# Attention scores as 64-row matmul pairs over plain hi/lo tiles, with a new head order in the sliding-window branch

A Trainium2 kernel in Tile, reviewed for correctness before it was run.

## The reference

~~~python
import math
import jax, jax.numpy as jnp
from jax import lax
import numpy as np
D_MODEL = 1024
BATCH = 1
SEQ = 1024
DEPTH = 1
DA_HEADS = 4
DA_HEAD_DIM = 64
DA_Q_BLOCK = 128
SW_HEADS = 8
SW_KV_HEADS = 2
SW_HEAD_DIM = 64
SW_WINDOW = 128
D_FF = 2816
CONV_WIDTH = 3
EPS = 1e-6
NEG_INF = -1e30
N_BRANCHES = 2
DA_QK_WIDTH = DA_HEADS * 2 * DA_HEAD_DIM
DA_V_WIDTH = DA_HEADS * 2 * DA_HEAD_DIM
SW_Q_WIDTH = SW_HEADS * SW_HEAD_DIM
SW_KV_WIDTH = SW_KV_HEADS * SW_HEAD_DIM
IN_SPLITS = (DA_QK_WIDTH, DA_QK_WIDTH, DA_V_WIDTH, SW_Q_WIDTH, SW_KV_WIDTH, SW_KV_WIDTH, D_MODEL, D_MODEL)
IN_COLS = 3 * DA_QK_WIDTH + SW_Q_WIDTH + 2 * SW_KV_WIDTH + N_BRANCHES * D_MODEL
kernel_name = "hybrid_diffattn_swa_sinks_convffn"
def rmsnorm(x, w):
    xf = x.astype(jnp.float32)
    y = xf * lax.rsqrt(jnp.mean(xf * xf, axis=-1, keepdims=True) + EPS)
    return (y * w.astype(jnp.float32)).astype(x.dtype)
def alibi_slopes(n_heads):
    h = jnp.arange(1, n_heads + 1, dtype=jnp.float32)
    return jnp.exp2(-8.0 * h / n_heads)
def split_cols(proj):
    idx = []
    acc = 0
    for w in IN_SPLITS[:-1]:
        acc += w
        idx.append(acc)
    return jnp.split(proj, idx, axis=-1)
def diff_attention(q, k, v, lam, lam_init, subln_w):
    B, S, _ = q.shape
    H, d = DA_HEADS, DA_HEAD_DIM
    nb = S // DA_Q_BLOCK
    q = q.reshape(B, S, H, 2, d)
    k = k.reshape(B, S, H, 2, d)
    v = v.reshape(B, S, H, 2 * d)
    slopes = alibi_slopes(H)
    qb = jnp.moveaxis(q.reshape(B, nb, DA_Q_BLOCK, H, 2, d), 1, 0)
    key_pos = jnp.arange(S)
    scale = d ** -0.5
    def block(args):
        q_blk, i = args
        s = jnp.einsum('bqhcd,bshcd->bhcqs', q_blk, k, preferred_element_type=jnp.float32) * scale
        q_pos = i * DA_Q_BLOCK + jnp.arange(DA_Q_BLOCK)
        dist = q_pos[:, None] - key_pos[None, :]
        logits = s - slopes[:, None, None, None] * dist.astype(jnp.float32)
        logits = jnp.where(dist >= 0, logits, NEG_INF)
        p = jax.nn.softmax(logits, axis=-1)
        a = p[:, :, 0] - lam * p[:, :, 1]
        return jnp.einsum('bhqs,bshe->bqhe', a.astype(v.dtype), v)
    o = lax.map(block, (qb, jnp.arange(nb)))
    o = jnp.moveaxis(o, 0, 1).reshape(B, S, H, 2 * d)
    o = rmsnorm(o, subln_w) * (1.0 - lam_init)
    return o.reshape(B, S, H * 2 * d)
def sliding_window_attention(q, k, v, sinks):
    B, S, _ = q.shape
    W, KVH, d = SW_WINDOW, SW_KV_HEADS, SW_HEAD_DIM
    G = SW_HEADS // KVH
    nb = S // W
    qb = q.reshape(B, nb, W, KVH, G, d)
    def windows(t):
        tb = t.reshape(B, nb, W, KVH, d)
        tpad = jnp.concatenate([jnp.zeros_like(tb[:, :1]), tb], axis=1)
        return jnp.concatenate([tpad[:, :-1], tpad[:, 1:]], axis=2)
    kw, vw = windows(k), windows(v)
    s = jnp.einsum('bnqkgd,bnskd->bnkgqs', qb, kw, preferred_element_type=jnp.float32) * (d ** -0.5)
    q_loc = jnp.arange(W) + W
    k_loc = jnp.arange(2 * W)
    dist = q_loc[:, None] - k_loc[None, :]
    key_abs = jnp.arange(nb)[:, None] * W + k_loc[None, :] - W
    valid = ((dist >= 0) & (dist < W))[None, :, :] & (key_abs >= 0)[:, None, :]
    slopes = alibi_slopes(SW_HEADS).reshape(KVH, G)
    logits = s - slopes[:, :, None, None] * dist.astype(jnp.float32)
    logits = jnp.where(valid[None, :, None, None], logits, NEG_INF)
    sink = jnp.broadcast_to(sinks.astype(jnp.float32).reshape(KVH, G, 1, 1), logits.shape[:-1] + (1,))
    p = jax.nn.softmax(jnp.concatenate([logits, sink], axis=-1), axis=-1)[..., :-1]
    o = jnp.einsum('bnkgqs,bnskd->bnqkgd', p.astype(v.dtype), vw)
    return o.reshape(B, S, KVH * G * d)
def conv_ffn(xn, w_up, conv_w, conv_b, w_down):
    S = xn.shape[1]
    u = xn @ w_up
    upad = jnp.pad(u, ((0, 0), (CONV_WIDTH - 1, 0), (0, 0)))
    c = conv_b
    for j in range(CONV_WIDTH):
        c = c + upad[:, j:j + S] * conv_w[j]
    gate, val = jnp.split(c, 2, axis=-1)
    return (jax.nn.silu(gate) * val) @ w_down
def setup_inputs(seed: int = 0) -> dict:
    key = jax.random.key(seed)
    ks = jax.random.split(key, 18)
    f32 = jnp.float32
    nrm = lambda k, shape, s: jax.random.normal(k, shape, f32) * s
    return {
        "x": nrm(ks[0], (BATCH, SEQ, D_MODEL), 1.0),
        "norm_mix_w": 1.0 + nrm(ks[1], (DEPTH, D_MODEL), 0.02),
        "w_in": nrm(ks[2], (DEPTH, D_MODEL, IN_COLS), D_MODEL ** -0.5),
        "lambda_q1": nrm(ks[3], (DEPTH, DA_HEAD_DIM), 0.1),
        "lambda_k1": nrm(ks[4], (DEPTH, DA_HEAD_DIM), 0.1),
        "lambda_q2": nrm(ks[5], (DEPTH, DA_HEAD_DIM), 0.1),
        "lambda_k2": nrm(ks[6], (DEPTH, DA_HEAD_DIM), 0.1),
        "subln_w": 1.0 + nrm(ks[7], (DEPTH, 2 * DA_HEAD_DIM), 0.02),
        "sinks": nrm(ks[8], (DEPTH, SW_HEADS), 0.5),
        "w_br_da": nrm(ks[9], (DEPTH, DA_V_WIDTH, D_MODEL), DA_V_WIDTH ** -0.5),
        "w_br_sw": nrm(ks[10], (DEPTH, SW_Q_WIDTH, D_MODEL), SW_Q_WIDTH ** -0.5),
        "w_mix_out": nrm(ks[11], (DEPTH, D_MODEL, D_MODEL), D_MODEL ** -0.5),
        "norm_ffn_w": 1.0 + nrm(ks[12], (DEPTH, D_MODEL), 0.02),
        "w_up": nrm(ks[13], (DEPTH, D_MODEL, 2 * D_FF), D_MODEL ** -0.5),
        "conv_w": nrm(ks[14], (DEPTH, CONV_WIDTH, 2 * D_FF), CONV_WIDTH ** -0.5),
        "conv_b": nrm(ks[15], (DEPTH, 2 * D_FF), 0.02),
        "w_down": nrm(ks[16], (DEPTH, D_FF, D_MODEL), D_FF ** -0.5),
        "norm_final_w": 1.0 + nrm(ks[17], (D_MODEL,), 0.02),
    }
def reference(x, norm_mix_w, w_in, lambda_q1, lambda_k1, lambda_q2, lambda_k2, subln_w, sinks,
              w_br_da, w_br_sw, w_mix_out, norm_ffn_w, w_up, conv_w, conv_b, w_down, norm_final_w):
    for l in range(DEPTH):
        lam_init = 0.8 - 0.6 * math.exp(-0.3 * l)
        xn = rmsnorm(x, norm_mix_w[l])
        proj = xn @ w_in[l]
        da_q, da_k, da_v, sw_q, sw_k, sw_v, g_da, g_sw = split_cols(proj)
        lam = (jnp.exp(jnp.sum(lambda_q1[l].astype(jnp.float32) * lambda_k1[l].astype(jnp.float32)))
               - jnp.exp(jnp.sum(lambda_q2[l].astype(jnp.float32) * lambda_k2[l].astype(jnp.float32)))
               + lam_init)
        y_da = diff_attention(da_q, da_k, da_v, lam, lam_init, subln_w[l])
        y_sw = sliding_window_attention(sw_q, sw_k, sw_v, sinks[l])
        merged = jax.nn.sigmoid(g_da) * (y_da @ w_br_da[l]) + jax.nn.sigmoid(g_sw) * (y_sw @ w_br_sw[l])
        x = x + merged @ w_mix_out[l]
        xn = rmsnorm(x, norm_ffn_w[l])
        x = x + conv_ffn(xn, w_up[l], conv_w[l], conv_b[l], w_down[l])
    return rmsnorm(x, norm_final_w)
_drawn_inputs = setup_inputs
def setup_inputs(seed=0):
    import zlib
    import numpy as np
    out = dict(_drawn_inputs(seed))
    spreads = {}
    factors = {'norm_mix_w': 3.219,
     'lambda_q1': 4.548,
     'lambda_k1': 3.298,
     'lambda_q2': 64.0,
     'subln_w': 6.116,
     'sinks': 32.133,
     'norm_ffn_w': 4.194,
     'conv_b': 4.136,
     'norm_final_w': 8.241}
    for name, (base, spread) in spreads.items():
        noise = np.random.default_rng([zlib.crc32(name.encode()), seed]).standard_normal(out[name].shape)
        drawn = base * np.exp(spread * noise) if base else spread * noise
        out[name] = __import__('jax').numpy.asarray(drawn.astype(out[name].dtype))
    for name, factor in factors.items():
        out[name] = (out[name] * factor).astype(out[name].dtype)
    return out
~~~

## The kernel before

This version passed the check below.

Parts that the change does not touch are left out, as marked.

~~~python
import math
from contextlib import ExitStack, nullcontext
import numpy as np
import concourse.bass as bass
import concourse.tile as tile
from concourse import mybir
from concourse.masks import make_identity
F32 = mybir.dt.float32
F32R = mybir.dt.float32r
AF = mybir.ActivationFunctionType
ALU = mybir.AluOpType
PSUM = bass.MemoryType.PSUM
DRAM = bass.MemoryType.DRAM
P = 128
D = 1024
T = 1024
KC = D // P
NB = T // P
H2 = 512
DFF = 2816
NF = DFF // P
EPS = 1e-6
RAW = 3
HP, HPB, HR = 7, 13, 11
STORE = (1, 6)
DEFER = (2, 4)
HK = NF // 2
CUTS = ((0, 6), (6, 11))
LPAD, RPAD = 480, 480
LAM_INIT = 0.2
STAGES = ("P1", "P2", "P5", "P6", "P3", "P7", "P4")
HALVES = ((2,), (0, 0, 0, 0, 1, 0, 1, 0), (0, 0, 0, 0, 1, 0, 1, 0), (0, 0, 0, 0, 1, 0, 1, 0), (0, 0, 0, 1, 1, 0, 1, 0), (1, 0, 1, 0, 1, 0, 1, 0), (0, 0, 1, 0, 1, 0, 1, 0), (4,))
NEGMASK = 1e30
C_NM, C_NF, C_NO, C_CB, C_CW, C_SUB, C_QS, C_SINK, C_LAM = 0, 8, 16, 24, 68, 200, 201, 205, 213
NVEC = C_LAM + 256
class Trunk:
    def __init__(self, tc, ins, out):
        self.tc, self.nc = tc, tc.nc
        (self.xT, self.w_in, self.w_br, self.w_mix, self.w_up, self.w_dn,
         self.vecs_d, self.bias_d) = ins
        self.out = out
        self.uid = 0
        self.stores = []
        self.uw = None
        self.front = None
        self.hs, self.defer, self.late = {}, [], []
    def name(self, s):
        self.uid += 1
        return f"{s}_{self.uid}"
    def tl(self, pool, shape, tag, dt=F32, **kw):
        return pool.tile(shape, dt, tag=tag, name=self.name(tag), **kw)
    def next_w(self, n=2):
        self.ahead(n)
        return self.wq.pop(0)
    def ahead(self, n):
        while len(self.wq) < n and self.wsrc and (self.wsrc[0][1] != "pair" or self.uw):
            src, nk, *eng = self.wsrc.pop(0)
            if nk == "pair":
                first, skip = eng or (False, 0)
                self.wq.append(self.split_pair(*self.sum_pair(src, first), skip))
            else:
                self.wq.append(self.load_w(src, nk, *eng))
        for i in range(min(2, len(self.wsrc)) if self.deep else 0):
            if len(self.wsrc[i]) == 2:
                self.wsrc[i] += None, None, self.load_raw(*self.wsrc[i])
    def sums_of(self):
        nc, d = self.nc, self.sd
        row = lambda m, r: self.w_dn[m].rearrange("p k c -> p (k c)")[:, r * HK * P:(r + 1) * HK * P]
        copy = lambda n, src: lambda m: nc.sync.dma_start(d[n][m], src(m))
        add = lambda n, o, r: lambda m: nc.gpsimd.dma_start(d[n][m], row(m + o, r), accum_op=ALU.add)
        for step in (copy("P5", lambda m: row(m + 4, 0)), copy("P7", lambda m: row(m + 4, 0)), add("P5", 4, 1), add("P7", 0, 0),
# ... lines 72 to 75 left out
    def sum_pair(self, src, first=False, idle=None):
        nc = self.nc
        g = self.tl(self.wp, [P, 2, 4, P], "raw", bufs=RAW)
        nc.sync.dma_start(g.rearrange("p a k c -> p (a k) c"), src[0])
        v = self.tl(self.wp, [P, 2, 4, P], "raw", bufs=RAW) if first and not idle else self.tl(self.uw, [P, 2, 4, P], idle or "rv", bufs=2)
        self.sync = nc.sync.dma_start(v.rearrange("p a k c -> p (a k) c"), src[1]).ins
        sa, sb = (self.tl(self.sfp[0], [P, 2, 4, P], self.sfp[1]) for _ in range(2))
        tt = nc.gpsimd.tensor_tensor
# ... lines 84 to 86 left out
        self.sum = tt(sb[:, 1], g[:, 1], sa[:, 1], ALU.subtract).ins
        return g, v, sa, sb
    def split_pair(self, g, v, sa, sb, skip=0, end=4):
        nc = self.nc
        ops = {}
        for pool, h, l, src, names in ((self.wp, "wh", "wl", g, ("A11", "A12")), (self.uw, "sh", "sl", sa, ("S1", "S2")),
# ... lines 93 to 98 left out
            if src is g:
                self.front = cast.ins, low.ins
            for i, name in enumerate(names):
                ops[name] = hi[:, i], lo[:, i]
        return ops
    def load_raw(self, src, nk):
        raw = self.tl(self.wp, [P, nk, P], "raw", bufs=RAW)
        self.nc.sync.dma_start(raw.rearrange("p (m k) c -> p m k c", m=src.shape[1]) if len(src.shape) == 4 else raw, src)
        return raw
    def load_w(self, src, nk=KC, eng=None, pool=None, raw=None):
        nc = self.nc
# ... lines 110 to 115 left out
        self.lo = (eng or nc.vector).tensor_tensor(wl, raw, wh.bitcast(F32), ALU.subtract)
        return wh, wl
    def mm3_both(self, ps, w, act, kcs=range(KC), late=(), o=0):
        kcs = list(kcs)
# ... lines 120 to 124 left out
    def mm3(self, ps, w, act, half, kcs=range(KC), first=True, last=True, o=0):
        nc = self.nc
        wh, wl = w
        kcs = list(kcs)
        for n, kc in enumerate(kcs):
            ah, al = act(kc, half)
            nc.tensor.matmul(ps, wh[:, kc + o, :], ah, start=first and n == 0, stop=False)
            nc.tensor.matmul(ps, wh[:, kc + o, :], al, start=False, stop=False)
            nc.tensor.matmul(ps, wl[:, kc + o, :], ah, start=False, stop=last and n == len(kcs) - 1)
    def col_sums(self, ps, sqs, n, c0):
        for b in range(n):
            for k, sq in enumerate(sqs):
                self.nc.tensor.matmul(ps[:, c0 + b:c0 + b + 1], sq[:, b * P:(b + 1) * P], self.ones,
                                      start=k == 0, stop=k == len(sqs) - 1)
    def rstd_cols(self, ssq_ps, n, width):
# ... lines 140 to 143 left out
        self.pow = nc.gpsimd.tensor_tensor(rs[:, :n], ms[:, :n], self.mhalf[:, :n], ALU.pow)
        return rs
    def spread(self, ps, rs, b0, n=4):
        for b in range(n):
            self.nc.tensor.transpose(ps[:, b * P:(b + 1) * P], rs[:, b0 + b:b0 + b + 1].to_broadcast([P, P]), self.ident)
    def run(self):
        nc, tc = self.nc, self.tc
        with ExitStack() as ctx:
            for side, n in (("left", LPAD), ("right", RPAD)):
                pad = ctx.enter_context(tc.tile_pool(name=f"pad_{side}", bufs=1, side=side))
                pad.tile([P, n // 4], F32, name=f"pad_{side}_t")
            self.cp = ctx.enter_context(tc.tile_pool(name="cp", bufs=1))
            self.st = ctx.enter_context(tc.tile_pool(name="st", bufs=4))
            self.dp = ctx.enter_context(tc.tile_pool(name="dp", bufs=1, space=DRAM))
            self.ident = self.cp.tile([P, P], F32, name="ident")
            make_identity(nc, self.ident)
            self.ones = self.cp.tile([P, 1], F32, name="ones")
            nc.gpsimd.memset(self.ones, 1.0)
            self.mhalf = self.cp.tile([P, 8], F32, name="mhalf")
            nc.gpsimd.memset(self.mhalf, -0.5)
            self.vecs = self.cp.tile([P, NVEC], F32, name="vecs")
            warm = self.cp.tile([P, 1], F32, name="warm")
            nc.scalar.dma_start(self.vecs[:, C_NM:C_NM + KC], self.vecs_d[:, C_NM:C_NM + KC])
            self.warm = lambda: nc.scalar.activation(warm, self.ones, AF.Exp)
            self.rstd = self.cp.tile([P, T], F32, name="rstd")
            self.gd = self.dp.tile([16, P, T], F32, name="gd")
            self.x2d = self.dp.tile([8, P, T], F32, name="x2d")
            self.hd = self.dp.tile([NF, P, T], F32, name="hd")
            self.yd = self.dp.tile([8, P, T], F32, name="yd")
            self.sd = {n: self.dp.tile([4, P, HK * P], F32, name="sd" + n) for n in ("P5", "P6", "P3", "P7")}
            self.wp = ctx.enter_context(tc.tile_pool(name="wp", bufs=2))
            self.qd = self.dp.tile([18, 2, P, T], F32, name="qd")
            self.xctx = ExitStack()
            self.xp = self.xctx.enter_context(tc.tile_pool(name="xp", bufs=1, side="right", reuse_waits="tile"))
# ... lines 178 to 180 left out
            self.psS = self.pctx.enter_context(tc.tile_pool(name="psS", bufs=2, space=PSUM, reuse_waits="tile"))
            self.psT = self.pctx.enter_context(tc.tile_pool(name="psT", bufs=2, space=PSUM, reuse_waits="tile"))
            self.psG = self.pctx.enter_context(tc.tile_pool(name="psG", bufs=2, space=PSUM, reuse_waits="tile"))
            gctx = ExitStack()
            self.gpool = gctx.enter_context(tc.tile_pool(name="gp", bufs=2, reuse_waits="tile"))
# ... lines 186 to 211 left out
    def project(self):
        nc, tc = self.nc, self.tc
        self.xh = [self.xp.tile([P, T], F32R, name=f"xh{k}") for k in range(KC)]
        self.xl = [self.xp.tile([P, T], F32R, name=f"xl{k}") for k in range(KC)]
        self.xact = lambda kc, hf: (self.xh[kc][:, hf * H2:(hf + 1) * H2], self.xl[kc][:, hf * H2:(hf + 1) * H2])
        with ExitStack() as ctx:
            e = ctx.enter_context
            psA = self.psT = e(tc.tile_pool(name="psA", bufs=8, space=PSUM, reuse_waits="tile"))
            tx = e(tc.tile_pool(name="tx", bufs=1, side="right", reuse_waits="tile"))
            self.uw = e(tc.tile_pool(name="uwa", bufs=2, reuse_waits="tile"))
            self.sfp = e(tc.tile_pool(name="sfa", bufs=2, reuse_waits="tile")), "sf"
            ts = [[[tx.tile([P, T], F32R, name=f"t{n}{p}{k}") for p in "hl"] for n in ("13", "42")] for k in range(4)]
# ... lines 224 to 253 left out
            for _ in range(8):
                nc.tensor.matmul(ps[2][1], zero[:, :P], zero, start=True, stop=True)
            def fetch(n, k0, k1, eng=None):
                src, raw = (t[:, :, k0:k1] for t in w3[n][:2])
                (eng or nc.sync).dma_start(raw, src)
            def piece(n, k0, k1):
                raw, wh, wl = (t[:, :, k0:k1] for t in w3[n][1:])
                nc.scalar.copy(wh, raw)
                nc.vector.tensor_tensor(wl, raw, wh.bitcast(F32), ALU.subtract)
            with tc.tile_pool(name="xrp", bufs=6, reuse_waits="tile") as xrp:
# ... lines 264 to 334 left out
                for k in range(1, 4):
# ... lines 336 to 343 left out
                    parts(k)
                pg.append(bank())
                self.mm3(pg[1], wg, self.xact, 1)
                for m, u in zip(self.plain, us):
# ... lines 348 to 354 left out
            tp = e(tc.tile_pool(name="tpa", bufs=1, reuse_waits="tile"))
            for m in self.plain[3:]:
                for hf, p in enumerate(pg):
                    g = self.tl(tp, [P, H2], ("u3", "u4")[hf])
                    nc.scalar.copy(g, p)
# ... lines 360 to 365 left out
            prods = (("P1", "A11", "B11"), ("P2", "A12", "B21"), ("P5", "S1", "T1"), ("P7", "S3", "T3"), ("P3", "S4", "B22"),
                     ("P6", "S2", "T2"), ("P4", "A22", "T4"))
            for j, ms in enumerate(self.pairs):
                w = self.next_w()
                pp = {}
# ... lines 371 to 375 left out
                for m, u in zip(ms, us):
                    if self.kind[m] == "g":
                        nc.sync.dma_start(self.gd[m - 18], u)
                    else:
                        nc.gpsimd.tensor_tensor(u, u, self.rstd, ALU.mult)
                        self.keep(m, u, (tp, "hi"))
        self.uw = None
    def recombine(self, ps, us, tp, o):
# ... lines 384 to 394 left out
        tt(c21, u3, ps["P4"], ALU.subtract)
    def keep(self, m, u, to):
        nc = self.nc
        if self.kind[m] == "v":
            nc.sync.dma_start(self.qd[m, 0], u)
            return
        hi = self.tl(to[0], [P, T], to[1], F32R)
        if self.kind[m] == "q":
            s = -0.125 * 4.0 ** (m + 1) if m < 4 else self.vecs[:, C_QS + m - 12:C_QS + m - 11]
            nc.scalar.mul(hi, u, s)
            nc.vector.scalar_tensor_tensor(u.bitcast(F32R), u, s, hi.bitcast(F32), ALU.mult, ALU.subtract)
        else:
            nc.scalar.copy(hi, u)
            nc.vector.tensor_tensor(u.bitcast(F32R), u, hi.bitcast(F32), ALU.subtract)
        nc.sync.dma_start(self.qd[m, 0], hi.bitcast(F32))
        nc.sync.dma_start(self.qd[m, 1], u)
    def attention(self):
        nc, tc = self.nc, self.tc
        with ExitStack() as ctx:
            e = ctx.enter_context
            self.ap = e(tc.tile_pool(name="ap", bufs=1, side="right", reuse_waits="tile"))
            self.fpool = e(tc.tile_pool(name="fyp", bufs=1, side="right", reuse_waits="tile"))
            ap = self.ap
            lt = self.tl(self.gpool, [P, 64], "g", bufs=2)
            ls = self.st.tile([P, 4], F32, name="ls")
# ... lines 420 to 424 left out
            self.neglam = self.cp.tile([P, 1], F32, name="neglam")
            nc.vector.tensor_tensor(self.neglam, ls[:, 3:4], ls[:, 2:3], ALU.subtract)
            nc.vector.tensor_scalar(self.neglam, self.neglam, LAM_INIT, None, ALU.subtract)
            self.nsink = self.cp.tile([P, 8], F32, name="nsink")
            nc.vector.tensor_scalar(self.nsink, self.vecs[:, C_SINK:C_SINK + 8], -1.0, None, ALU.mult)
            self.subw = self.cp.tile([P, 1], F32, name="subw")
            nc.vector.tensor_scalar(self.subw, self.vecs[:, C_SUB:C_SUB + 1], 1.0 - LAM_INIT, None, ALU.mult)
            self.bias = ap.tile([P, T + 256], F32, name="bias")
            nc.sync.dma_start(self.bias, self.bias_d)
            later = []
            st = self.q_stacks(0), self.kv_stacks(0)
# ... lines 436 to 465 left out
            self.flush(0)
    def store(self, dst, src):
        self.stores.append((dst, src))
    def flush(self, keep):
        while len(self.stores) > keep:
            self.nc.scalar.dma_start(*self.stores.pop(0))
    def back_half(self, m, hf):
        if hf == 0:
            self.pw = self.next_w()
        ps = self.tl(self.psG, [P, H2], "g")
        self.mm3(ps, self.pw, self.xact, hf)
        g = self.tl(self.gpool, [P, H2], "g", bufs=2)
        self.nc.scalar.copy(g, ps)
        self.nc.scalar.dma_start(self.gd[m - 18, :, hf * H2:(hf + 1) * H2], g)
    def q_stacks(self, u):
        r = []
        for m in ((u,), (12, 13), (14, 15))[max(u - 3, 0)]:
            for c in range(2):
                a, b = slice(c * 64, c * 64 + 64), slice(64 - c * 64, 128 - c * 64)
                s = self.tl(self.ap, [P, T], "u", F32R, bufs=11)
                for part, to in enumerate((a, b)):
                    self.nc.sync.dma_start(s[to].bitcast(F32), self.qd[m, part, a])
                r.append(s)
        return r
    def k_stack(self, m, c):
        r = []
        for part in range(2):
            t = self.tl(self.ap, [P, T], "u", F32R, bufs=11)
            for to in range(2):
                self.nc.sync.dma_start(t[64 * to:64 * to + 64].bitcast(F32), self.qd[m, part, c * 64:c * 64 + 64])
            r.append(t)
        return r
    def kv_stacks(self, u):
        return [self.k_stack(4 + u, c) for c in range(2)] if u < 4 else self.k_stack(16, u - 4)
    def v32(self, m):
        v = self.tl(self.fpool, [P, T], "f", bufs=2)
        self.nc.sync.dma_start(v, self.qd[m, 0])
        return v
    def v_parts(self, u):
        nc = self.nc
        v32 = self.v32(8 + u)
        vh = self.tl(self.ap, [P, NB, P], "v", F32R, bufs=3)
        vl = self.tl(self.ap, [P, NB, P], "v", F32R, bufs=3)
        for b0 in (0, 4):
            ps = self.tl(self.psT, [P, 4, P], "t")
            for b in range(4):
                nc.tensor.transpose(ps[:, b, :], v32[:, (b0 + b) * P:(b0 + b + 1) * P], self.ident)
            nc.scalar.copy(vh[:, b0:b0 + 4, :], ps)
            nc.vector.tensor_tensor(vl[:, b0:b0 + 4, :], ps, vh[:, b0:b0 + 4, :].bitcast(F32), ALU.subtract)
        self.vhl = (vh, vl)
    def da_at(self, r):
        t = {}
        for g in range((2 * r + 2 + 3) // 4):
            for part in range(2):
                t[g, part] = self.tl(self.ap, [P, 4, 256], "aT", F32R, bufs=5)
        for part in range(2):
            j = 2 * r + 1
            self.nc.gpsimd.memset(t[j // 4, part][:, j % 4, 0:P].bitcast(F32), 0.0)
        return t
    def da_step(self, h, i, st, aT):
        nc, ap = self.nc, self.ap
        q, k = st
        slope = 4.0 ** -(h + 1)
        w = (i + 1) * P
        lo = P if w == 640 else 0
        cuts = ((0, 256),) if i == 0 else ((0, w),) if w <= H2 else ((0, H2 - lo), (H2 - lo, w))
        pr = []
        for c in range(2):
            sc = self.tl(self.psS, [P, T], "sc")
            qs = q[c][:, i * P:(i + 1) * P]
            for part in range(2):
                for n0, n1 in cuts:
                    nc.tensor.matmul(sc[:, lo + n0:lo + n1], qs, k[c][part][:, n0:n1], start=part == 0, stop=part == 1)
            L = self.tl(ap, [P, T], "L", bufs=4)
            s = self.tl(self.st, [P, 4], "sm", bufs=8)
            o = 896 - i * P
            nc.vector.tensor_tensor_reduce(L[:, :w], sc[:, lo:lo + w], self.bias[:, o:o + w], slope, 3e38, ALU.add, ALU.min, s[:, 0:1])
            nc.scalar.activation(L[:, :w], L[:, :w], AF.Exp, bias=s[:, 0:1], scale=-1.0, accum_out=s[:, 1:2] if c else self.s0[:, i:i + 1])
            pr.append(L)
        nc.vector.reciprocal(s[:, 2:3], s[:, 1:2])
        nc.vector.tensor_scalar(s[:, 3:4], self.s0[:, i:i + 1], s[:, 2:3], self.neglam, ALU.mult, ALU.mult)
        nc.vector.scalar_tensor_tensor(pr[0][:, :w], pr[1][:, :w], s[:, 3:4], pr[0][:, :w], ALU.mult, ALU.add)
        qo = (i % 2) * P
        for j0 in range(0, i + 1, 4):
            nj = min(4, i + 1 - j0)
            ps = self.tl(self.psT, [P, 4, P], "t")
            for j in range(nj):
                nc.tensor.transpose(ps[:, j, :], pr[0][:, (j0 + j) * P:(j0 + j + 1) * P], self.ident)
            hi, lo = aT[j0 // 4, 0], aT[j0 // 4, 1]
            nc.scalar.copy(hi[:, :nj, qo:qo + P], ps[:, :nj, :])
            nc.vector.tensor_tensor(lo[:, :nj, qo:qo + P], ps[:, :nj, :], hi[:, :nj, qo:qo + P].bitcast(F32), ALU.subtract)
    def da_av(self, h, r, aT, y):
# ... lines 558 to 561 left out
        for j in range(nj):
            hi, lo = aT[j // 4, 0][:, j % 4, :], aT[j // 4, 1][:, j % 4, :]
            nc.tensor.matmul(ps[:, :256], vh[:, j, :], hi, start=j == 0, stop=False)
            nc.tensor.matmul(ps[:, :256], vh[:, j, :], lo, start=False, stop=False)
            nc.tensor.matmul(ps[:, :256], vl[:, j, :], hi, start=False, stop=j == nj - 1)
        nc.scalar.copy(y[:, r * 256:(r + 1) * 256], ps[:, :256])
    def da_norm(self, h, y):
        nc, ap = self.nc, self.ap
        sqs, s0 = [], self.s0
        for hf in range(2):
            sqs.append(self.tl(ap, [P, H2], "sq", bufs=1))
            nc.scalar.activation(sqs[hf], y[:, hf * H2:(hf + 1) * H2], AF.Square)
            if hf == 0:
# ... lines 575 to 577 left out
        def sums():
# ... lines 579 to 584 left out
            nc.gpsimd.tensor_tensor(rs, rs, r0, ALU.mult)
            box.append(rs)
        def half(hf):
            ps = self.tl(self.psT, [P, H2], "t")
# ... lines 589 to 591 left out
            if hf == 1:
                self.store(self.yd[h], y)
        return [sums, lambda: half(0), lambda: half(1)]
    def sw_v(self, v32):
        nc = self.nc
        self.vsw = [self.tl(self.ap, [P, 4, 2, 2, 64], "v", F32R, bufs=3) for _ in range(2)]
        for n, t in enumerate(self.vsw):
            ps = self.tl(self.psT, [P, 4, 2, 64], "t")
            for b in range(4):
                nc.tensor.transpose(ps[:, b], v32[:, (4 * n + b) * P:(4 * n + b + 1) * P], self.ident)
            nc.scalar.copy(t[:, :, :, 0, :], ps)
            for g in range(2):
                nc.vector.tensor_tensor(t[:, :, g, 1, :], ps[:, :, g, :], t[:, :, g, 0, :].bitcast(F32), ALU.subtract)
    def sw_step(self, g, n, st):
        nc, ap = self.nc, self.ap
        q, k = st
        k0 = max(n - 1, 0) * P
        w = P if n == 0 else 256
        bo = T + (P if n == 0 else 0)
        sc = self.tl(self.psS, [P, 4, 256], "sc")
        s = self.tl(self.st, [P, 4, 4], "sw", bufs=4)
        L = self.tl(ap, [P, 4, 256], "L", bufs=4)
        for h in range(4):
            for part in range(2):
                nc.tensor.matmul(sc[:, h, :], q[h][:, n * P:(n + 1) * P], k[part][:, k0:k0 + 256], start=part == 0, stop=part == 1)
        a, at, we = (0, w, w + 1) if n == 0 else (1, 0, w)
        nc.gpsimd.tensor_copy(L[:, :, at:at + 1], self.nsink[:, 4 * g:4 * g + 4].unsqueeze(2))
        for h in range(4):
            slope, ns = 2.0 ** -(4 * g + h + 1), self.nsink[:, 4 * g + h:4 * g + h + 1]
            nc.vector.tensor_tensor_reduce(L[:, h, a:w], sc[:, h, a:w], self.bias[:, bo + a:bo + w], slope, ns, ALU.add, ALU.min, s[:, 0, h:h + 1])
        for h in range(4):
            nc.scalar.activation(L[:, h, :we], L[:, h, :we], AF.Exp, bias=s[:, 0, h:h + 1], scale=-1.0, accum_out=s[:, 2, h:h + 1])
        nc.vector.reciprocal(s[:, 3, :], s[:, 2, :])
        if n:
            nc.gpsimd.memset(L[:, :, 0:1], 0.0)
        for h in range(4):
            self.last = nc.vector.tensor_scalar(L[:, h, a:w], L[:, h, a:w], s[:, 3, h:h + 1], None, ALU.mult)
        po = self.tl(self.psT, [P, H2], "t")
        nblk = w // P
        parts = []
        for b in range(nblk):
            ps = self.tl(self.psT, [P, 4, P], "t")
            for h in range(4):
                nc.tensor.transpose(ps[:, h, :], L[:, h, b * P:(b + 1) * P], self.ident)
            pt = self.tl(ap, [P, 2, 4, P], "aT", F32R, bufs=5)
            hi, lo = pt[:, 0], pt[:, 1]
            nc.scalar.copy(hi, ps)
            nc.vector.tensor_tensor(lo, ps, hi.bitcast(F32), ALU.subtract)
            parts.append((hi, lo))
        for b, (hi, lo) in enumerate(parts):
            kb = k0 // P + b
            va = self.vsw[kb // 4][:, kb % 4, g]
            for m, pt in enumerate((hi, lo)):
                nc.tensor.matmul(po, va, pt, start=b == 0 and m == 0, stop=b == nblk - 1 and m == 1)
        t = self.tl(self.gpool, [P, 4, P], "g", bufs=2)[0:64]
        nc.scalar.copy(t, po[64:128].rearrange("p (h q) -> p h q", h=4))
        pv = po[0:64].rearrange("p (c e q) -> p c e q", c=2, e=2)
        tv = t.rearrange("p (c e) q -> p c e q", e=2)
        y = self.tl(ap, [P, 2, P], "ys", bufs=3)
        for e in range(2):
            nc.vector.tensor_tensor(y[64 * e:64 * e + 64], pv[:, :, e], tv[:, :, e], ALU.add)
        self.store(self.yd[4 + 2 * g:6 + 2 * g, :, n * P:(n + 1) * P].rearrange("c p q -> p c q"), y)
    def rest(self, gctx):
        nc, tc = self.nc, self.tc
        with ExitStack() as ctx:
            e = ctx.enter_context
            mctx = ExitStack()
            mh, ml = [], []
            with gctx, ExitStack() as bctx:
                yrp = bctx.enter_context(tc.tile_pool(name="yrp", bufs=4, reuse_waits="tile"))
                yp = bctx.enter_context(tc.tile_pool(name="yp", bufs=1, reuse_waits="tile"))
                bp = bctx.enter_context(tc.tile_pool(name="bp", bufs=2, reuse_waits="tile"))
                parts = []
                for c in range(8):
                    with tc.high_priority(200):
                        r = self.tl(yrp, [P, T], "yr")
                        nc.sync.dma_start(r, self.yd[c])
                    parts.append(self.split(*(yp.tile([P, T], F32R, name=f"y{p}{c}") for p in "hl"), r))
                    if self.back[7][0]:
# ... lines 671 to 673 left out
                mp = mctx.enter_context(tc.tile_pool(name="mp", bufs=1, side="right", reuse_waits="tile"))
                for m in range(KC):
                    w = self.next_w()
                    gs = []
                    for br in range(2):
                        g = self.tl(bp, [P, T], "gr", bufs=4)
                        nc.sync.dma_start(g, self.gd[8 * br + m])
                        i = nc.gpsimd.tensor_tensor(g, g, self.rstd, ALU.mult)
                        if m == 0:
                            tc.add_manual_dep(i.ins, self.last.ins.name, mybir.DependencyInfo(mybir.DependencyClass.Sync, mybir.DependencyReason.DATA),
                                              reason="softmax first")
                        with tc.issue_after(self.hi.ins) if br else nullcontext():
                            nc.scalar.activation(g, g, AF.Sigmoid)
                        gs.append(g)
                    ps = self.tl(self.psS, [P, T], "sc")
                    self.mm3_both(ps, w, yact[0], range(4))
                    nc.vector.tensor_tensor(gs[0], gs[0], ps, ALU.mult)
# ... lines 691 to 696 left out
                    a = mp.tile([P, T], F32R, name=f"mh{m}")
                    b = mp.tile([P, T], F32R, name=f"ml{m}")
                    nc.scalar.copy(a, gs[0])
                    nc.vector.tensor_tensor(b, gs[0], a.bitcast(F32), ALU.subtract)
                    mh.append(a)
                    ml.append(b)
            pair = self.mix(mh, ml, mctx)
            self.hidden(pair)
            self.down()
    def split(self, hi, lo, src, eng=None):
        self.nc.scalar.copy(hi, src)
        self.lo = (eng or self.nc.vector).tensor_tensor(lo, src, hi.bitcast(F32), ALU.subtract)
        return hi, lo
    def mix(self, mh, ml, mctx):
        nc, tc = self.nc, self.tc
        self.fctx = ExitStack()
        self.cpl = self.fctx.enter_context(tc.tile_pool(name="cpl", bufs=2, reuse_waits="tile"))
        self.xctx2 = ExitStack()
        xc = self.xctx2.enter_context(tc.tile_pool(name="xc", bufs=1, reuse_waits="tile"))
        self.B = {}
        xt = {(n, k, p): xc.tile([P, w], F32R, name=f"{n}_{k}{p}") for n, w in (("B11", H2), ("B21", H2), ("T13", T), ("B22", H2)) for k in range(4) for p in "hl"}
        self.sfp = self.xctx2.enter_context(tc.tile_pool(name="sfp", bufs=2, reuse_waits="tile")), "sf"
# ... lines 719 to 722 left out
        xtp = self.tctx.enter_context(tc.tile_pool(name="xtp", bufs=2, reuse_waits="tile"))
        xw = {}
        for i, m in enumerate(self.mix_order):
            x2 = self.tl(xtp, [P, T], "x2")
            nc.sync.dma_start(x2, self.xT[m])
            w = self.next_w()
            ps = self.tl(self.psS, [P, T], "sc")
            self.mm3_both(ps, w, mact, late=(KC - 1,) if i == 0 else ())
            self.flush(0)
# ... lines 732 to 747 left out
        self.pctx.close()
        return pair
    def operands(self, xt, xtp, xw, k):
        tt = self.nc.vector.tensor_tensor
        (b11, b12), (b21, b22) = ([xw[kc][:, hf * H2:(hf + 1) * H2] for hf in range(2)] for kc in (k, k + 4))
        def put(name, t):
            hi, lo = self.split(xt[name, k, "h"], xt[name, k, "l"], t)
            if name == "T13":
                self.B["T1", k], self.B["T3", k] = ((hi[:, c], lo[:, c]) for c in (slice(0, H2), slice(H2, T)))
            else:
                self.B[name, k] = hi, lo
# ... lines 759 to 761 left out
        if k == 3:
            self.t42.append(xw[k + 4])
        t4, t2 = (self.t42[k][:, c] for c in (slice(0, H2), slice(H2, T)))
        tt(b11, b12, b11, ALU.subtract)
        tt(b12, b22, b12, ALU.subtract)
# ... lines 767 to 769 left out
    def product(self, ps, a, b, ks=range(4), first=True, last=True, skip=False, low=False):
        nc = self.nc
        ks = list(ks)
        ah, al = a
        todo = [(n, k, p) for n, k in enumerate(ks) for p in range(3)]
        for n, k, p in sorted(todo, key=lambda t: t[2] == 2) if low else todo:
            bh, bl = self.B[b, k]
            nc.tensor.matmul(ps, (ah, ah, al)[p][:, k, :], (bh, bl, bh)[p], start=first and n == p == 0,
                             stop=last and p == 2 and n == len(ks) - 1, skip_group_check=skip)
    def hidden(self, pair):
        nc, tc = self.nc, self.tc
        with ExitStack() as ctx:
            e = ctx.enter_context
            psF = e(tc.tile_pool(name="psF", bufs=8, space=PSUM, reuse_waits="tile"))
            self.psT = psF
            xc2 = e(tc.tile_pool(name="xc2", bufs=1, side="right", reuse_waits="tile"))
            self.uw = e(tc.tile_pool(name="uw", bufs=3, side="right", reuse_waits="tile"))
# ... lines 787 to 792 left out
            for j in range(NF):
                w, ps = ready.pop(j) if j else (w0, {})
                if j == 0:
# ... lines 796 to 798 left out
                    for k in range(4):
                        hi, lo = self.split(*(xc2.tile([P, T], F32R, name=f"T42_{k}{p}") for p in "hl"), self.t42[k])
                        self.B["T4", k], self.B["T2", k] = ((hi[:, c], lo[:, c]) for c in (slice(0, H2), slice(H2, T)))
                    self.tctx.close()
                    tp = e(tc.tile_pool(name="tp", bufs=2, side="right", reuse_waits="tile"))
# ... lines 804 to 862 left out
    def open_down(self):
        tc = self.tc
        self.dctx = ExitStack()
        self.hrp = self.dctx.enter_context(tc.tile_pool(name="hrp", bufs=HR, reuse_waits="tile"))
        self.hp = self.dctx.enter_context(tc.tile_pool(name="hp", bufs=HP, reuse_waits="tile"))
# ... lines 868 to 906 left out
    def scaled(self, m, us, after=None):
# ... lines 908 to 910 left out
        if after is not None:
            self.tc.add_manual_dep(i.ins, after.ins.name, mybir.DependencyInfo(mybir.DependencyClass.Sync, mybir.DependencyReason.DATA), reason="later")
# ... lines 913 to 926 left out
    def down(self):
        nc, tc = self.nc, self.tc
        with ExitStack() as ctx:
            e = ctx.enter_context
            psD = self.psD = e(tc.tile_pool(name="psD", bufs=4, space=PSUM, reuse_waits="tile"))
            xp = e(tc.tile_pool(name="x3p", bufs=1, side="right", reuse_waits="tile"))
            self.hpb = e(tc.tile_pool(name="hpb", bufs=HPB, side="right", reuse_waits="tile"))
# ... lines 934 to 936 left out
            x3 = xp.tile([P, KC, T], F32, name="x3")
# ... lines 938 to 963 left out
            def product(ps, w, stage, c, start, a=0, b=H2, each=None):
                k0, k1 = CUTS[c]
                for k in range(k0, k1):
                    h, l = (t[:, a:b] for t in self.B[stage, k])
                    for i, (v, x) in enumerate(((w[0], h), (w[0], l), (w[1], h))):
                        nc.tensor.matmul(ps, v[:, k - k0, :], x, start=start and k == i == 0, stop=k == HK - 1 and i == 2, skip_group_check=True)
                    if each:
                        each(k)
# ... lines 972 to 979 left out
            for k in range(11):
                loads.setdefault(8 + k // 2, []).append(("B12", k))
                loads.setdefault(14 + k // 2, []).append(("B22", k))
            for k in range(1, 6):
                loads[7 + k].insert(0, ("B11", k))
            count = {0: 3, 1: 2, 3: 1, 4: 1, 6: 2, 7: 2}
            chains, owed, tail, i = [{}, {}], [], [], 0
            for stage in STAGES:
                which, start, o, hf, done = plan[stage]
                for c in range(2):
                    for m in range(4):
# ... lines 991 to 999 left out
                        if i % 8 == 2 and i < 32:
                            r, h = ((0, 0), (4, 1), (0, 1), (4, 0))[i // 8]
                            with tc.issue_after(self.load.ins):
                                nc.sync.dma_start(x3[:, r:r + 4, h * H2:(h + 1) * H2], self.x2d[r:r + 4, :, h * H2:(h + 1) * H2].rearrange("m p t -> p m t"))
                        for l in loads.get(i, ()):
                            fetch(*l)
# ... lines 1006 to 1059 left out
    def last_norm(self, psD, sqs, x3, t0, a, b, pieces):
        nc = self.nc
        n, box = (b - a) // P, []
        def sums():
            ssq = self.tl(psD, [P, H2], "d")
            self.col_sums(ssq, sqs, n, 0)
            box.append(self.rstd_cols(ssq, n, D))
        def spread():
            ps = self.tl(psD, [P, H2], "d")
# ... lines 1069 to 1074 left out
        def scale(i):
            ps, rs = box[1:]
            for m0, m1, eng in pieces[i:i + 1]:
                x = x3[:, m0:m1, t0 + a:t0 + b]
                r = rs if eng is nc.gpsimd else ps[:, :b - a]
                eng.tensor_tensor(x, x, r.unsqueeze(1).to_broadcast([P, m1 - m0, b - a]), ALU.mult)
                (nc.scalar if i % 2 else nc.sync).dma_start(
                    self.out[m0:m1, :, t0 + a:t0 + b].rearrange("m p t -> p m t"), x)
        return [sums, spread] + [lambda i=i: scale(i) for i in range(len(pieces))]
def _chunks(w):
    k, n = w.shape
    return np.ascontiguousarray(w.reshape(k // P, P, n // P, P).transpose(2, 1, 0, 3))
def _cols(v):
    return np.ascontiguousarray(v.reshape(-1, P).T)
def _bias():
    p = np.arange(P, dtype=np.float32)[:, None]
    d = 896 + p - np.arange(T, dtype=np.float32)[None, :]
    da = np.where(d >= 0, d, np.float32(NEGMASK))
    d = 128 + p - np.arange(256, dtype=np.float32)[None, :]
    sw = np.where((d >= 0) & (d < 128), d, np.float32(NEGMASK))
    return np.concatenate([da, sw], 1).astype(np.float32)
def kernel(x, norm_mix_w, w_in, lambda_q1, lambda_k1, lambda_q2, lambda_k2, subln_w, sinks,
           w_br_da, w_br_sw, w_mix_out, norm_ffn_w, w_up, conv_w, conv_b, w_down, norm_final_w):
    import concourse.bacc as _bacc
    from concourse.bass_utils import run_bass_kernel_spmd as _run
    a = lambda t: np.asarray(t)
    rep = lambda v: np.broadcast_to(a(v).reshape(1, -1), (P, a(v).size))
    qs = np.empty((P, 4), np.float32)
    for h in range(8):
        qs[64 * (h % 2):64 * (h % 2) + 64, h // 2] = -0.125 * 2.0 ** (h + 1)
    cw = a(conv_w)[0].reshape(3, 2 * NF, P).transpose(2, 1, 0).reshape(P, -1)
    vecs = np.concatenate(
        [_cols(a(norm_mix_w)[0]), _cols(a(norm_ffn_w)[0]), _cols(a(norm_final_w)), _cols(a(conv_b)[0]), cw,
         a(subln_w)[0].reshape(P, 1), qs, rep(sinks), rep(lambda_q1), rep(lambda_k1), rep(lambda_q2), rep(lambda_k2)], 1)
    ins = {
        "xT": np.ascontiguousarray(a(x)[0].T).reshape(KC, P, T),
        "w_in": _chunks(a(w_in)[0]),
        "w_br": _chunks(np.concatenate([a(w_br_da)[0], a(w_br_sw)[0]], 0)),
        "w_mix": _chunks(a(w_mix_out)[0]),
        "w_up": _chunks(a(w_up)[0]),
        "w_down": _chunks(a(w_down)[0]),
        "vecs": np.ascontiguousarray(vecs),
        "bias": _bias(),
    }
    nc = _bacc.Bacc("TRN2", target_bir_lowering=False, num_devices=1, dynamic_dma_scratch_size=1024)
    arrays, args = {}, []
    for name, v in ins.items():
        arrays[f"in_{name}"] = v
        args.append(nc.dram_tensor(f"in_{name}", v.shape, mybir.dt.from_np(v.dtype), kind="ExternalInput").ap())
    out = nc.dram_tensor("out_T", (KC, P, T), F32, kind="ExternalOutput").ap()
# ... lines 1125 to 1127 left out
    got = np.asarray(r.results[0]["out_T"])
    return np.ascontiguousarray(got.reshape(D, T).T).reshape(1, T, D)
~~~

## The change

The score matmuls of both attention branches stop using stacked operands, in which the hi and lo parts of one half-head filled the 128 rows. `parts_of` loads hi and lo tiles in their DRAM row order. Each product becomes three 64-row terms (hi·hi, lo·hi, hi·lo), and the two row halves of the array work on two half-heads or heads into different PSUM banks. The sliding-window heads are held in the order 0, 2, 1, 3 so that each row half keeps to one bank. Slopes, sinks and the output rearrangement follow that order. The differential branch needs four operand tiles per head instead of six.

~~~diff
--- before.py
+++ after.py
@@ -32,8 +32,10 @@
 HALVES = ((2,), (0, 0, 0, 0, 1, 0, 1, 0), (0, 0, 0, 0, 1, 0, 1, 0), (0, 0, 0, 0, 1, 0, 1, 0), (0, 0, 0, 1, 1, 0, 1, 0), (1, 0, 1, 0, 1, 0, 1, 0), (0, 0, 1, 0, 1, 0, 1, 0), (4,))
 NEGMASK = 1e30
 C_NM, C_NF, C_NO, C_CB, C_CW, C_SUB, C_QS, C_SINK, C_LAM = 0, 8, 16, 24, 68, 200, 201, 205, 213
 NVEC = C_LAM + 256
+TERMS = ((0, 0), (1, 0), (0, 1))
+HEADS = (0, 2, 1, 3)
 class Trunk:
     def __init__(self, tc, ins, out):
         self.tc, self.nc = tc, tc.nc
         (self.xT, self.w_in, self.w_br, self.w_mix, self.w_up, self.w_dn,
@@ -477,16 +479,17 @@
         g = self.tl(self.gpool, [P, H2], "g", bufs=2)
         self.nc.scalar.copy(g, ps)
         self.nc.scalar.dma_start(self.gd[m - 18, :, hf * H2:(hf + 1) * H2], g)
     def q_stacks(self, u):
+        return [self.parts_of(m) for m in ((u,), (12, 13), (14, 15))[max(u - 3, 0)]]
+    def parts_of(self, m):
         r = []
-        for m in ((u,), (12, 13), (14, 15))[max(u - 3, 0)]:
+        for part in range(2):
+            t = self.tl(self.ap, [P, T], "u", F32R, bufs=11)
             for c in range(2):
-                a, b = slice(c * 64, c * 64 + 64), slice(64 - c * 64, 128 - c * 64)
-                s = self.tl(self.ap, [P, T], "u", F32R, bufs=11)
-                for part, to in enumerate((a, b)):
-                    self.nc.sync.dma_start(s[to].bitcast(F32), self.qd[m, part, a])
-                r.append(s)
+                a = slice(64 * c, 64 * c + 64)
+                self.nc.sync.dma_start(t[a].bitcast(F32), self.qd[m, part, a])
+            r.append(t)
         return r
     def k_stack(self, m, c):
         r = []
         for part in range(2):
@@ -495,9 +498,9 @@
                 self.nc.sync.dma_start(t[64 * to:64 * to + 64].bitcast(F32), self.qd[m, part, c * 64:c * 64 + 64])
             r.append(t)
         return r
     def kv_stacks(self, u):
-        return [self.k_stack(4 + u, c) for c in range(2)] if u < 4 else self.k_stack(16, u - 4)
+        return self.parts_of(4 + u) if u < 4 else self.k_stack(16, u - 4)
     def v32(self, m):
         v = self.tl(self.fpool, [P, T], "f", bufs=2)
         self.nc.sync.dma_start(v, self.qd[m, 0])
         return v
@@ -529,14 +532,15 @@
         w = (i + 1) * P
         lo = P if w == 640 else 0
         cuts = ((0, 256),) if i == 0 else ((0, w),) if w <= H2 else ((0, H2 - lo), (H2 - lo, w))
         pr = []
-        for c in range(2):
-            sc = self.tl(self.psS, [P, T], "sc")
-            qs = q[c][:, i * P:(i + 1) * P]
-            for part in range(2):
-                for n0, n1 in cuts:
-                    nc.tensor.matmul(sc[:, lo + n0:lo + n1], qs, k[c][part][:, n0:n1], start=part == 0, stop=part == 1)
+        scs = [self.tl(self.psS, [P, T], "sc") for _ in range(2)]
+        for n0, n1 in cuts:
+            for n, (qp, kp) in enumerate(TERMS):
+                for c, sc in enumerate(scs):
+                    r = slice(64 * c, 64 * c + 64)
+                    nc.tensor.matmul(sc[:, lo + n0:lo + n1], q[0][qp][r, i * P:(i + 1) * P], k[kp][r, n0:n1], start=n == 0, stop=n == 2)
+        for c, sc in enumerate(scs):
             L = self.tl(ap, [P, T], "L", bufs=4)
             s = self.tl(self.st, [P, 4], "sm", bufs=8)
             o = 896 - i * P
             nc.vector.tensor_tensor_reduce(L[:, :w], sc[:, lo:lo + w], self.bias[:, o:o + w], slope, 3e38, ALU.add, ALU.min, s[:, 0:1])
@@ -610,15 +614,17 @@
         bo = T + (P if n == 0 else 0)
         sc = self.tl(self.psS, [P, 4, 256], "sc")
         s = self.tl(self.st, [P, 4, 4], "sw", bufs=4)
         L = self.tl(ap, [P, 4, 256], "L", bufs=4)
-        for h in range(4):
-            for part in range(2):
-                nc.tensor.matmul(sc[:, h, :], q[h][:, n * P:(n + 1) * P], k[part][:, k0:k0 + 256], start=part == 0, stop=part == 1)
+        for c in range(2):
+            for i, (qp, kp) in enumerate(TERMS):
+                for e in range(2):
+                    r = slice(64 * e, 64 * e + 64)
+                    nc.tensor.matmul(sc[:, 2 * e + c, :], q[c][qp][r, n * P:(n + 1) * P], k[kp][r, k0:k0 + 256], start=i == 0, stop=i == 2)
         a, at, we = (0, w, w + 1) if n == 0 else (1, 0, w)
         nc.gpsimd.tensor_copy(L[:, :, at:at + 1], self.nsink[:, 4 * g:4 * g + 4].unsqueeze(2))
         for h in range(4):
-            slope, ns = 2.0 ** -(4 * g + h + 1), self.nsink[:, 4 * g + h:4 * g + h + 1]
+            slope, ns = 2.0 ** -(4 * g + HEADS[h] + 1), self.nsink[:, 4 * g + h:4 * g + h + 1]
             nc.vector.tensor_tensor_reduce(L[:, h, a:w], sc[:, h, a:w], self.bias[:, bo + a:bo + w], slope, ns, ALU.add, ALU.min, s[:, 0, h:h + 1])
         for h in range(4):
             nc.scalar.activation(L[:, h, :we], L[:, h, :we], AF.Exp, bias=s[:, 0, h:h + 1], scale=-1.0, accum_out=s[:, 2, h:h + 1])
         nc.vector.reciprocal(s[:, 3, :], s[:, 2, :])
@@ -644,10 +650,10 @@
             for m, pt in enumerate((hi, lo)):
                 nc.tensor.matmul(po, va, pt, start=b == 0 and m == 0, stop=b == nblk - 1 and m == 1)
         t = self.tl(self.gpool, [P, 4, P], "g", bufs=2)[0:64]
         nc.scalar.copy(t, po[64:128].rearrange("p (h q) -> p h q", h=4))
-        pv = po[0:64].rearrange("p (c e q) -> p c e q", c=2, e=2)
-        tv = t.rearrange("p (c e) q -> p c e q", e=2)
+        pv = po[0:64].rearrange("p (e c q) -> p c e q", c=2, e=2)
+        tv = t.rearrange("p (e c) q -> p c e q", e=2)
         y = self.tl(ap, [P, 2, P], "ys", bufs=3)
         for e in range(2):
             nc.vector.tensor_tensor(y[64 * e:64 * e + 64], pv[:, :, e], tv[:, :, e], ALU.add)
         self.store(self.yd[4 + 2 * g:6 + 2 * g, :, n * P:(n + 1) * P].rearrange("c p q -> p c q"), y)
@@ -1104,9 +1110,9 @@
         qs[64 * (h % 2):64 * (h % 2) + 64, h // 2] = -0.125 * 2.0 ** (h + 1)
     cw = a(conv_w)[0].reshape(3, 2 * NF, P).transpose(2, 1, 0).reshape(P, -1)
     vecs = np.concatenate(
         [_cols(a(norm_mix_w)[0]), _cols(a(norm_ffn_w)[0]), _cols(a(norm_final_w)), _cols(a(conv_b)[0]), cw,
-         a(subln_w)[0].reshape(P, 1), qs, rep(sinks), rep(lambda_q1), rep(lambda_k1), rep(lambda_q2), rep(lambda_k2)], 1)
+         a(subln_w)[0].reshape(P, 1), qs, rep(a(sinks).reshape(2, 2, 2).transpose(0, 2, 1)), rep(lambda_q1), rep(lambda_k1), rep(lambda_q2), rep(lambda_k2)], 1)
     ins = {
         "xT": np.ascontiguousarray(a(x)[0].T).reshape(KC, P, T),
         "w_in": _chunks(a(w_in)[0]),
         "w_br": _chunks(np.concatenate([a(w_br_da)[0], a(w_br_sw)[0]], 0)),
~~~

## The check

The check is the build for the chip, then a run in the instruction-level simulator with its race detector on. The run must end, and the outputs must be finite and agree with the reference within bounds. The ways it can end:

A. it passes
B. a data race: two accesses to the same memory (SBUF, PSUM or DRAM) that nothing orders, a PSUM bank conflict among them
C. a semaphore race: a wait that different increments can meet, or an increment or clear that is not ordered with a wait and can change what the wait sees
D. deadlock or hang: instructions wait on each other for ever, whether the build finds the cycle, the simulator stops, or the run times out
E. NaN or inf turns up in an output or on the way
F. wrong values: finite, but they differ from the reference by more than the check allows
G. a read of memory that was never written or still holds another tile's data, or an access out of bounds
H. the build refuses the kernel: no space, an operand or instruction that the hardware rules do not allow, or a check of the builder such as low-precision accumulation
I. the chip stops the program with an error

## The review, before the run

**PSUM banks, differential branch.** This is the largest new exposure. PE row tiles that run together must not write one bank, as the Trainium skill's PSUM page says. `scs` holds two `[P, T]` fp32 tiles of two banks each. Row half `c` writes only `scs[c]`, so the halves never meet.
- Cuts land on bank edges. For `w == 640`, `lo` is 128 and the ranges are 128:512 and 512:768. For 768, 896 and 1024 the split is at 512.
- Each cut finishes its three terms before the next cut starts. `start=n == 0` and `stop=n == 2` give one open group per bank.

**PSUM banks, sliding window.** `sc` is `[P, 4, 256]`, so positions 0 and 1 are bank 0 and positions 2 and 3 are bank 1. The index `2 * e + c` sends row half `e` to bank `e`.
- Within a bank the `c=0` group stops before the `c=1` group starts. The later start clears bits, not data.
- `k` lo arrives last, so the `c=1` start could be ready before the third `c=0` term. Tile's same-bank ordering holds it back. The old loop had the same shape, with heads 0 and 1 sharing a bank and part 1 needing `k` lo.

**Slots.** `da_step` now takes both `sc` slots before either is read, and `psS` has `bufs=2`. Each slot is freed by its `tensor_tensor_reduce`, which needs `bias`, an `L` slot and an `sm` slot (`bufs=8`). `L` keeps four slots at two per step, so no cycle forms.
- Tag `u` has 11 slots. A differential unit falls from 6 to 4 tiles and a window unit stays at 6. The worst overlap is 6+6, the same as before.

**Loads and layout.** `parts_of` fills rows 0:64 and 64:128 with two DMAs, so no row is unwritten.
- Differential: chunk `u` rows `64c` hold q half `c`, and chunk `4 + u` rows `64c` hold k half `c`. Both operands use the same `r`, so their start partitions agree at 0 or 64.
- Window: `k_stack(16, g)` still puts the KV head on both halves. `q[c][qp][r]` is head `4g + 2c + e`.

**Head order.** Position `2e + c` holds head `2c + e`, which gives 0, 2, 1, 3 and equals `HEADS`.
- Slope uses `HEADS[h]`. The query scale in `qs` goes by true head on chunk and row, so it still cancels the slope.
- Sinks: `reshape(2, 2, 2).transpose(0, 2, 1)` turns [g, c, e] into [g, e, c], so column `4g + 2e + c` is sink `4g + 2c + e`.
- Output: `"p (e c q) -> p c e q"` and `"p (e c) q -> p c e q"` take position `2e + c` to chunk `c`, rows `64e`. That is the layout the store to `yd[4 + 2 * g:6 + 2 * g]` expects.
- Denominators, transposes and `L` stay in position order throughout.

**Names.** `da_step` uses `n` and `r` without touching `i`. `sw_step` uses `i`, leaving `n` alone. `s` after the loop is still the `c=1` tile.

**Numerics.** Lo·lo is dropped. `mm3` and `product` use the same three-term form elsewhere. The lost term is second order in the rounding residue, small against logits of order ten.

**Operand rules.** The moving width is at least 256 and at most 512. K=64 at row 0 or 64 is a legal row tile, output starts at partition 0 and M is 128.

**Least trusted place.** The float32r matmul on rows 64:128 with no explicit tile position is new in the code shown. If the builder objected to that form, it would refuse the kernel. The tensor-engine page derives the row tile from the operands' start partition, so acceptance is likely. The elided attention loop appears only to pass `st` through.

A 88%, B 2%, C 0.5%, D 2%, E 0.5%, F 3%, G 1%, H 2.5%, I 0.5%

Forecast: A

## The result

The version passed the check.

## An earlier try

An earlier version of this change failed with a data race:

~~~text
PsumBankConflict: PSUM bank conflict (core 0): PE WRITE(sc_722_3876) and the earlier PE WRITE(sc_722_3876) both use PSUM bank 1, partitions 0-31, and nothing orders them: the earlier instruction is PE instruction #2016 and engine PE is only synchronized with PE instructions through #2003. PSUM collision: two Tensor Engine matmuls from different row tiles (stationary operands at SBUF partitions 64 and 0, tiling mode 64x128) write the same PSUM bank quadrant (partitions 0-127 and 0-127) without ordering. The PE array runs different row tiles of one tiling mode concurrently; on trn2 this is NRT error 1004 (PSUM_COLLISION) at 4 or more fp32 columns per matmul and silently wrong sums at 1-2 columns. Order the two with a semaphore wait, or put them on different banks. (neuron-cc's scheduler fences such pairs, in a pass concourse does not run; Tile serializes the accesses to each PSUM bank.)
[cut]
~~~

From that version to this one:

~~~diff
--- before.py
+++ after.py
@@ -28,18 +28,19 @@
 CUTS = ((0, 6), (6, 11))
 LPAD, RPAD = 480, 480
 LAM_INIT = 0.2
 STAGES = ("P1", "P2", "P5", "P6", "P3", "P7", "P4")
 HALVES = ((2,), (0, 0, 0, 0, 1, 0, 1, 0), (0, 0, 0, 0, 1, 0, 1, 0), (0, 0, 0, 0, 1, 0, 1, 0), (0, 0, 0, 1, 1, 0, 1, 0), (1, 0, 1, 0, 1, 0, 1, 0), (0, 0, 1, 0, 1, 0, 1, 0), (4,))
 NEGMASK = 1e30
 C_NM, C_NF, C_NO, C_CB, C_CW, C_SUB, C_QS, C_SINK, C_LAM = 0, 8, 16, 24, 68, 200, 201, 205, 213
 NVEC = C_LAM + 256
 TERMS = ((0, 0), (1, 0), (0, 1))
+HEADS = (0, 2, 1, 3)
 class Trunk:
     def __init__(self, tc, ins, out):
         self.tc, self.nc = tc, tc.nc
         (self.xT, self.w_in, self.w_br, self.w_mix, self.w_up, self.w_dn,
          self.vecs_d, self.bias_d) = ins
         self.out = out
         self.uid = 0
         self.stores = []
         self.uw = None
@@ -608,27 +609,27 @@
     def sw_step(self, g, n, st):
         nc, ap = self.nc, self.ap
         q, k = st
         k0 = max(n - 1, 0) * P
         w = P if n == 0 else 256
         bo = T + (P if n == 0 else 0)
         sc = self.tl(self.psS, [P, 4, 256], "sc")
         s = self.tl(self.st, [P, 4, 4], "sw", bufs=4)
         L = self.tl(ap, [P, 4, 256], "L", bufs=4)
-        for pair in ((0, 3), (2, 1)):
+        for c in range(2):
             for i, (qp, kp) in enumerate(TERMS):
-                for h in pair:
-                    r = slice(64 * (h % 2), 64 * (h % 2) + 64)
-                    nc.tensor.matmul(sc[:, h, :], q[h // 2][qp][r, n * P:(n + 1) * P], k[kp][r, k0:k0 + 256], start=i == 0, stop=i == 2)
+                for e in range(2):
+                    r = slice(64 * e, 64 * e + 64)
+                    nc.tensor.matmul(sc[:, 2 * e + c, :], q[c][qp][r, n * P:(n + 1) * P], k[kp][r, k0:k0 + 256], start=i == 0, stop=i == 2)
         a, at, we = (0, w, w + 1) if n == 0 else (1, 0, w)
         nc.gpsimd.tensor_copy(L[:, :, at:at + 1], self.nsink[:, 4 * g:4 * g + 4].unsqueeze(2))
         for h in range(4):
-            slope, ns = 2.0 ** -(4 * g + h + 1), self.nsink[:, 4 * g + h:4 * g + h + 1]
+            slope, ns = 2.0 ** -(4 * g + HEADS[h] + 1), self.nsink[:, 4 * g + h:4 * g + h + 1]
             nc.vector.tensor_tensor_reduce(L[:, h, a:w], sc[:, h, a:w], self.bias[:, bo + a:bo + w], slope, ns, ALU.add, ALU.min, s[:, 0, h:h + 1])
         for h in range(4):
             nc.scalar.activation(L[:, h, :we], L[:, h, :we], AF.Exp, bias=s[:, 0, h:h + 1], scale=-1.0, accum_out=s[:, 2, h:h + 1])
         nc.vector.reciprocal(s[:, 3, :], s[:, 2, :])
         if n:
             nc.gpsimd.memset(L[:, :, 0:1], 0.0)
         for h in range(4):
             self.last = nc.vector.tensor_scalar(L[:, h, a:w], L[:, h, a:w], s[:, 3, h:h + 1], None, ALU.mult)
         po = self.tl(self.psT, [P, H2], "t")
@@ -644,20 +645,20 @@
             nc.vector.tensor_tensor(lo, ps, hi.bitcast(F32), ALU.subtract)
             parts.append((hi, lo))
         for b, (hi, lo) in enumerate(parts):
             kb = k0 // P + b
             va = self.vsw[kb // 4][:, kb % 4, g]
             for m, pt in enumerate((hi, lo)):
                 nc.tensor.matmul(po, va, pt, start=b == 0 and m == 0, stop=b == nblk - 1 and m == 1)
         t = self.tl(self.gpool, [P, 4, P], "g", bufs=2)[0:64]
         nc.scalar.copy(t, po[64:128].rearrange("p (h q) -> p h q", h=4))
-        pv = po[0:64].rearrange("p (c e q) -> p c e q", c=2, e=2)
-        tv = t.rearrange("p (c e) q -> p c e q", e=2)
+        pv = po[0:64].rearrange("p (e c q) -> p c e q", c=2, e=2)
+        tv = t.rearrange("p (e c) q -> p c e q", e=2)
         y = self.tl(ap, [P, 2, P], "ys", bufs=3)
         for e in range(2):
             nc.vector.tensor_tensor(y[64 * e:64 * e + 64], pv[:, :, e], tv[:, :, e], ALU.add)
         self.store(self.yd[4 + 2 * g:6 + 2 * g, :, n * P:(n + 1) * P].rearrange("c p q -> p c q"), y)
     def rest(self, gctx):
         nc, tc = self.nc, self.tc
         with ExitStack() as ctx:
             e = ctx.enter_context
             mctx = ExitStack()
@@ -1104,19 +1105,19 @@
     from concourse.bass_utils import run_bass_kernel_spmd as _run
     a = lambda t: np.asarray(t)
     rep = lambda v: np.broadcast_to(a(v).reshape(1, -1), (P, a(v).size))
     qs = np.empty((P, 4), np.float32)
     for h in range(8):
         qs[64 * (h % 2):64 * (h % 2) + 64, h // 2] = -0.125 * 2.0 ** (h + 1)
     cw = a(conv_w)[0].reshape(3, 2 * NF, P).transpose(2, 1, 0).reshape(P, -1)
     vecs = np.concatenate(
         [_cols(a(norm_mix_w)[0]), _cols(a(norm_ffn_w)[0]), _cols(a(norm_final_w)), _cols(a(conv_b)[0]), cw,
-         a(subln_w)[0].reshape(P, 1), qs, rep(sinks), rep(lambda_q1), rep(lambda_k1), rep(lambda_q2), rep(lambda_k2)], 1)
+         a(subln_w)[0].reshape(P, 1), qs, rep(a(sinks).reshape(2, 2, 2).transpose(0, 2, 1)), rep(lambda_q1), rep(lambda_k1), rep(lambda_q2), rep(lambda_k2)], 1)
     ins = {
         "xT": np.ascontiguousarray(a(x)[0].T).reshape(KC, P, T),
         "w_in": _chunks(a(w_in)[0]),
         "w_br": _chunks(np.concatenate([a(w_br_da)[0], a(w_br_sw)[0]], 0)),
         "w_mix": _chunks(a(w_mix_out)[0]),
         "w_up": _chunks(a(w_up)[0]),
         "w_down": _chunks(a(w_down)[0]),
         "vecs": np.ascontiguousarray(vecs),
         "bias": _bias(),
~~~

## Why

The deciding rule is that matmuls of one tiling mode from different row halves of the PE array must not write the same PSUM bank quadrant unless something orders them. Program order on the tensor engine does not count as that order. The earlier try shows this, because both of its writes were PE instructions and the detector still reported that "nothing orders them".

**Sliding window.** `sc` is `[P, 4, 256]` in fp32, so positions 0 and 1 share one bank and positions 2 and 3 share the other.
- The earlier try looped `for pair in ((0, 3), (2, 1)):` with rows chosen by `h % 2`. Within a pair the banks differed.
- Across the pairs they crossed. Head 0 (rows 0:64) and then head 1 (rows 64:128) wrote the first bank. Head 3 (rows 64:128) and then head 2 (rows 0:64) wrote the second.
- The message names one tile for both writes, with stationary operands at partitions 64 and 0. In the differential branch, which is the same in both versions, one tile is written by one row half only. The reported tile therefore belongs to `sw_step`.
- The new line writes `sc[:, 2 * e + c, :]` from rows `64 * e`. Positions 0 and 1 come from rows 0:64 and positions 2 and 3 from rows 64:128, so each bank has one row half for the whole step.

**Differential.** `scs` is two tiles of two banks, and row half `c` writes only `scs[c]`. The cuts meet at column 512 of the tile, also for `w == 640` with `lo` 128, so no matmul spans banks and each group closes before the next cut.

**Slot reuse.** A differential step takes two `sc` slots and a window step takes one, so a physical bank may pass from one row half to the other. Between the two uses stands the `tensor_tensor_reduce` that reads the scores. It follows the old writes, and the slot's next write follows it. All four window heads are read, so both banks are covered.

**Head order.** The bank fix moves head `2c + e` to position `2e + c`, and every per-head item must follow.
- `HEADS = (0, 2, 1, 3)` gives the slope.
- `reshape(2, 2, 2).transpose(0, 2, 1)` gives the sinks.
- `"p (e c q) -> p c e q"` and its partner for `t` give the output.
- A slope left at `h` would give head 2, at position 1, a factor of `2.0 ** -(4 * g + 2)` in place of `2.0 ** -(4 * g + 3)`. That does not match its query scale, and the values would be wrong with no race (not run).

**Operands.** `parts_of` fills both row halves of each tile, and q and k are sliced with the same `r`. `k_stack` still copies the shared KV head to both halves for the window branch.

**Numerics.** The old stacked form included lo·lo, and the three `TERMS` drop it. The run stayed within the bounds.

**Not settled.** The message says that Tile serializes the accesses to each PSUM bank, yet the detector found nothing that orders this pair. Whether Tile fixed only their issue order, without a wait, is not shown. The pass does not give the numerical margin. No time was shown, so any gain is not established.

## On a chip

The pass shows that no two row halves write one bank unordered under the simulator's rule. It does not show that 64-row float32r matmuls overlap or run cleanly on silicon. The skill's PSUM page does measure error 1004, or silently wrong sums at 1-2 columns, when row tiles share a bank and quadrant, which is the hazard this layout avoids; a chip run of this kernel is not shown.

## The review in hindsight

The forecast was right. The deciding step was "The index `2 * e + c` sends row half `e` to bank `e`", together with "Row half `c` writes only `scs[c]`" for the differential branch. The earlier try failed on exactly that property.

"Tile's same-bank ordering holds it back" is about the issue order of two groups in one bank, and nothing shown contradicts it. The earlier try shows something else: for writes from different row tiles the detector does not accept PE issue order. Here both groups come from the same row half, so that rule does not apply to them. The same row half would not by itself keep a scheduler from issuing the later start early.

One argument was narrower than its wording: "so the halves never meet" is true within one call. Slots of `psS` also pass between differential steps and window steps, and there the intervening `tensor_tensor_reduce` closes the case. The review named that read under slots but did not tie it to the row halves.

The place trusted least, the builder's acceptance of rows 64:128, gave no trouble.

## What to carry to other kernels

When matmuls are split into row tiles, write down for each PSUM bank which row half writes it over the whole life of the tile, not only within one concurrent pair. Do not count PE program order, or Tile's bank tracking, as order between two matmuls from different row tiles of one tiling mode that write one bank quadrant with no other engine's read of it between them. If the bank rule forces a new position order, follow it through every per-position constant, input vector and output rearrangement.
